# A change to a kernel

A Trainium2 kernel in raw Bass. Each change is traced through the code before it is run; then its result is given, and at the end why.

## The inputs

From the reference program:

~~~python
D_MODEL = 1024
BATCH = 1
SEQ = 1024
DEPTH = 1
HEAD_DIM = 64
Q_BLOCK = 128
EPS = 1e-6
A_HEADS = 8
A_W = A_HEADS * HEAD_DIM
B_HEADS = 8
B_W = B_HEADS * HEAD_DIM
B_Q_RANK = 256
B_KV_RANK = 128
IDX_HEADS = 8
IDX_DIM = 32
IDX_TOPK_MAX = 256
C_GROUPS = ((128, 1), (512, 4), (2048, 16))
C_HEADS_PER_GROUP = 4
C_HEADS = C_HEADS_PER_GROUP * len(C_GROUPS)
C_W = C_HEADS * HEAD_DIM
IN_WIDTHS = (A_W, A_W, A_W, A_HEADS, A_W,
             B_Q_RANK, B_KV_RANK, IDX_DIM, IDX_HEADS, B_W,
             C_W, C_W, C_W, C_W,
             D_MODEL, D_MODEL, D_MODEL)
D_IN = sum(IN_WIDTHS)
kernel_name = "hybrid_fox_dsa_dilated_gated"
F32 = jnp.float32
_drawn_inputs = setup_inputs
def setup_inputs(seed: int = 0) -> dict:
    key = jax.random.key(seed)
    ks = jax.random.split(key, 16)
    nrm = lambda k, shape, fan_in: jax.random.normal(k, shape, F32) * (fan_in ** -0.5)
    return {
        "x": jax.random.normal(ks[0], (BATCH, SEQ, D_MODEL), F32),
        "norm_g": 1.0 + 0.05 * jax.random.normal(ks[1], (DEPTH, D_MODEL), F32),
        "w_in": nrm(ks[2], (DEPTH, D_MODEL, D_IN), D_MODEL),
        "b_forget": 1.0 + 0.5 * jax.random.normal(ks[3], (DEPTH, A_HEADS), F32),
        "g_cq": 1.0 + 0.05 * jax.random.normal(ks[4], (DEPTH, B_Q_RANK), F32),
        "w_uq": nrm(ks[5], (DEPTH, B_Q_RANK, B_W), B_Q_RANK),
        "w_uq_idx": nrm(ks[6], (DEPTH, B_Q_RANK, IDX_HEADS * IDX_DIM), B_Q_RANK),
        "g_ckv": 1.0 + 0.05 * jax.random.normal(ks[7], (DEPTH, B_KV_RANK), F32),
        "w_ukv": nrm(ks[8], (DEPTH, B_KV_RANK, 2 * HEAD_DIM), B_KV_RANK),
        "w_a": nrm(ks[9], (DEPTH, A_W, D_MODEL), A_W),
        "w_b": nrm(ks[10], (DEPTH, B_W, D_MODEL), B_W),
        "w_c": nrm(ks[11], (DEPTH, C_W, D_MODEL), C_W),
        "w_o": nrm(ks[12], (DEPTH, D_MODEL, D_MODEL), D_MODEL),
        "final_g": 1.0 + 0.05 * jax.random.normal(ks[13], (D_MODEL,), F32),
    }
def setup_inputs(seed=0):
    import zlib
    import numpy as np
    out = dict(_drawn_inputs(seed))
    spreads = {}
    factors = {'g_ckv': 6.884}
    for name, (base, spread) in spreads.items():
        noise = np.random.default_rng([zlib.crc32(name.encode()), seed]).standard_normal(out[name].shape)
        drawn = base * np.exp(spread * noise) if base else spread * noise
        out[name] = __import__('jax').numpy.asarray(drawn.astype(out[name].dtype))
    for name, factor in factors.items():
        out[name] = (out[name] * factor).astype(out[name].dtype)
    return out
~~~

## The kernel

This version passes the check below. Parts that the changes do not touch are left out, as marked.

~~~python
from contextlib import ExitStack
import numpy as np
import concourse.bass as bass
from concourse import mybir
P = 128
D = 1024
T = 1024
KC = D // P
TB = T // P
HALF = 512
HD = 64
A_HEADS, B_HEADS, C_HEADS, IDX_HEADS = 8, 8, 12, 8
IDX_DIM = 32
TOPK = 256
ROUNDS = TOPK // 8
EPS = 1e-6
SCALE = HD ** -0.5
C_GROUPS = ((128, 1), (512, 4), (2048, 16))
NEG = -1e30
CAUSAL = -1e38
TAKEN = -3e38
SELECT_US = {"c": (0.9, 2.2), "c_merge": (2.0, 0.0), "a": (0.0, 3.2)}
WIDTHS = (("qa", 512), ("ka", 512), ("va", 512), ("fa", 8), ("za", 512), ("cq", 256), ("ckv", 128), ("kidx", 32),
          ("widx", 8), ("zb", 512), ("qc", 768), ("kc", 768), ("vc", 768), ("zc", 768), ("ga", D), ("gb", D), ("gc", D))
COL, at = {}, 0
# ... lines 26 to 29 left out
ALU = mybir.AluOpType
ACTF = mybir.ActivationFunctionType
RAW = 3
SPL = 3
PTS = {"a": 4, "b": 2, "c": 4}
LOW = 32
ROWS = LOW + C_HEADS
NCH = {"a": 4, "b": 4, "c": 6}
def c_slope(h):
    return float(np.float32(2.0 ** (-8.0 * (h + 1) / C_HEADS)))
def build_plan():
# ... lines 41 to 43 left out
    def use(b):
        uses[b] += 1
        return b, uses[b] - 1
    def ring():
        count["ring"] += 1
        return use(2 + count["ring"] % 2)
    def nxt(name, n=1):
        count[name] += n
        return count[name] - n
    def step(kind, **kw):
        plan.append((kind, kw))
        return kw
    later, defer = [], [False]
    def flush_later():
        while later:
            later.pop(0)()
    def tile_pieces(kind, c, src, chunks=KC, **kw):
# ... lines 61 to 87 left out
    def tile(*args, **kw):
        for _ in tile_pieces(*args, **kw):
            pass
    fill, owed = [], [0.0]
    def pump(pieces):
        owed[0] += pieces
        while owed[0] >= 1 and fill:
            owed[0] -= 1
            flush_later()
            try:
                next(fill[0])
            except StopIteration:
                fill.pop(0)
                owed[0] += 1
        if not fill:
            owed[0] = 0.0
    def flush():
        while fill:
            pump(1)
        flush_later()
# ... lines 108 to 165 left out
    def attend(br, after):
        units, before = [], {}
        for ch in range(NCH[br]):
            def v_turns(ch=ch):
                flush()
                for half in range(2):
                    tiles["V" + br, ch, half] = ring()
                    step("v_turn", br=br, ch=ch, half=half, use=tiles["V" + br, ch, half])
                fill.extend(qkv(br, ch + 1) if ch + 1 < NCH[br] else after())
# ... lines 175 to 177 left out
                def bcast(ch=ch):
                    for th in range(2):
                        for h in (2 * ch, 2 * ch + 1):
                            tiles["negc", h, th] = ring()
                            step("c_bcast", h=h, th=th, u=tiles["negc", h, th])
                before.setdefault(at, []).append(bcast)
            for b in range(TB):
                W = {0: P * min(b + 1, 2), 1: P * (b % 2 + 1), 2: P}[ch // 2] if br == "c" else P * (b + 1)
# ... lines 186 to 188 left out
    def qkv(br, ch):
        return [tile_pieces(w + br, ch, "h") for w in "qkv"]
    def share_turns(br):
        for half in range(2):
            step("share_turn", br=br, half=half, use=ring(), hs=nxt("hs"))
# ... lines 194 to 207 left out
    for th in range(2):
# ... lines 209 to 226 left out
        def project(kind, th):
            if h < IDX_HEADS:
                step(kind, h=h, th=th, u=ring(), hs=nxt("hs"))
                if kind == "i_q":
                    low[h] = count["hs"]
        beside = [lambda: project("i_q", 0), lambda: project("i_q", 1), lambda: pump(1), lambda: project("b_q", 0),
                  lambda: project("b_q", 1), lambda: None]
        for i, other in zip(range(2, TB), beside):
# ... lines 235 to 271 left out
def hybrid_layer_kernel(nc, x, norm_g, w_in, b_forget, g_cq, w_uq, w_uq_idx, g_ckv, w_ukv, w_a, w_b, w_c, w_o, final_g,
# ... lines 273 to 275 left out
    with ExitStack() as ctx:
        def sb(name, shape, dt=F32, es=ctx):
            return es.enter_context(nc.sbuf_tensor(name, shape, dt))
        def psum(name, cols):
            return ctx.enter_context(nc.psum_tensor(name, [P, cols], F32))
        def sem(name):
            return ctx.enter_context(nc.semaphore(name))
        hs = sb("hs", [P, 2, KC, T], F32R)
        w_raw = sb("w_raw", [P, RAW, 4, P])
        w_hl = sb("w_hl", [P, SPL, 2, 4, P], F32R)
        score = sb("score", [P, P * TB * (TB + 1) // 2])
        rowsT = sb("rowsT", [ROWS, T], F32R)
        sel = sb("sel", [ROWS, A_HEADS, HD], F32R)
        ident = sb("ident", [P, P])
        ident_b = sb("ident_b", [P, P], BF16)
        tri_b = sb("tri_b", [P, P], BF16)
        with ExitStack() as es:
            vb_low = sb("vb_low", [P, TB, HD], F32R, es)
        c_tables = sb("c_tables", [P, 9 * HD])
        band, pairs = c_tables[:, 0:2 * P], c_tables[:, 2 * P:3 * P]
        stat = c_tables[:, 3 * P:9 * HD].rearrange("p (g b a h) -> p g b a h", g=3, b=TB, a=2)
        gn = sb("gn", [P, KC])
        gq = sb("gq", [P, 3])
        bf = sb("bf", [A_HEADS, 1])
        wnat = sb("wnat", [P, TB, IDX_HEADS])
        den = wnat
        top8 = sb("top8", [P, 8])
        nmax = sb("nmax", [P, 8])
        ssq = sb("ssq", [P, TB])
        rstd = sb("rstd", [P, 3, TB])
        def at(kib, name, shape, dt=F32):
            with ExitStack() as es:
                if kib:
                    sb(name + "_below", [P, int(kib * 256)], F32, es)
                return sb(name, shape, dt, es)
        xn, junk = at(0, "xn", [P, TB, D]), at(36, "junk", [P, D])
        cq_hl, ckv_hl = at(0, "cq_hl", [P, 2, 2, T], F32R), at(16, "ckv_hl", [P, 2, T], F32R)
        ix_hl = at(52, "ix_hl", [P, 2, 2, IDX_HEADS, 4, IDX_DIM], F32R)
        uq_hl = at(68, "uq_hl", [P, 2, 2, B_HEADS, 2, HD], F32R)
        ukv_hl, kidx_hl = at(84, "ukv_hl", [P, 2, 3, HD], F32R), at(36, "kidx_hl", [P, T], F32R)
        c_raw = [at(k, f"c_raw{n}", [P, T]) for n, k in enumerate((28, 32, 48))]
        c_tmp, small = at(40, "c_tmp", [P, 2, T]), at(86, "small", [P, T])
        uq_raw, ix_raw = at(90, "uq_raw", [P, 2, B_HEADS, HD]), at(94, "ix_raw", [P, 2, IDX_HEADS, IDX_DIM])
        ukv_raw, ones = at(96, "ukv_raw", [P, 2, HD]), at(96.5, "ones", [P, P])
        iq_st, bq_st, relu_t = at(40, "iq_st", [P, 2, T], F32R), at(32, "bq_st", [P, T], F32R), at(86, "relu_t", [P, 2, T])
        v_st = at(48, "v_st", [P, 2, TB, HD], F32R)
        Y = {"c": at(0, "yc", [P, 6, T]), "a": at(0, "ya", [P, 4, T]), "b": at(64, "yb", [P, 4, T])}
        Q = {"c": [at(k, f"qc{k}", [P, T]) for k in (24, 36)],
             "a": [at(k, f"qa{k}", [P, 2, T], F32R) for k in (80, 16)]}
        K = {"c": [at(k, f"kc{k}", [P, T]) for k in (28, 40)],
             "a": [at(k, f"ka{k}", [P, 2, T], F32R) for k in (88, 56)]}
        V = {"c": [at(k, f"vc{k}", [P, TB, P]) for k in (32, 44)], "a": [at(k, f"va{k}", [P, TB, P]) for k in (68, 24)],
             "b": at(96, "vb", [P, TB, HD], F32R)}
        VT = {"c": at(48, "vtc", [P, T]), "a": at(72, "vta", [P, T])}
        PR = {"c": at(52, "pc", [P, 2, 2 * P]), "a": at(28, "pa", [P, 2, T]), "b": at(32, "pb", [P, 2, T])}
        PT = {"c": at(54, "ptc", [P, 4, 4, P]), "a": at(36, "pta", [P, 4, 4, P]), "b": at(40, "ptb", [P, 2, 2, 4, P], F32R)}
        bmc = at(62, "bmc", [P, 2, 2 * P])
        negc, selA = at(44, "negc", [P, 2, T]), at(52, "selA", [ROWS, A_HEADS, P], F32R)
        khb, qb, srow = at(80, "khb", [P, 2, T], F32R), at(88, "qb", [P, 2, T], F32R), at(76, "srow", [P, T])
        statT, natS = at(24, "statT", [8, 3, T]), at(36, "natS", [P, TB, 3, 2, 4])
        eS, wS, shareN = at(37, "eS", [P, 3, TB, 4]), at(38, "wS", [P, 3, TB, 4]), at(39, "shareN", [P, TB, 3, 4])
        mxS = at(40, "mxS", [P, TB, 4])
        shareC, selC = at(64, "shareC", [ROWS, T], F32R), at(68, "selC", [ROWS, C_HEADS, HD], F32R)
        YH = {"c": at(0, "ych", [P, 6, T], F32R), "a": at(0, "yah", [P, 4, T], F32R), "b": at(64, "ybh", [P, 4, T], F32R)}
        YL = {"c": at(24, "ycl", [P, 6, T], F32R), "a": at(16, "yal", [P, 4, T], F32R), "b": at(0, "ybl", [P, 4, T], F32R)}
# ... lines 341 to 344 left out
        xo_a, xo_b = at(48, "xo_a", [P, 4, D]), at(0, "xo_b", [P, 4, D])
        xo = [(xo_a if b < 4 else xo_b)[:, b % 4, :] for b in range(TB)]
        fg, junk_o = score[:, 0:D], score[:, D:2 * D]
        bank = [psum(f"bank{i}", HALF) for i in range(4)]
        slot = [psum(f"slot{i}", T) for i in range(2)]
        banks8 = [bank[0][:], bank[1][:], bank[2][:], bank[3][:], slot[0][:, 0:HALF], slot[0][:, HALF:T],
                  slot[1][:, 0:HALF], slot[1][:, HALF:T]]
        qb_dram = nc.dram_tensor("qb_scratch", [B_HEADS, P, T], F32R, kind="Internal").ap()
        kb_dram = nc.dram_tensor("kb_scratch", [P, 2, T], F32R, kind="Internal").ap()
        vb_dram = nc.dram_tensor("vb_scratch", [P, 2, TB, HD], F32R, kind="Internal").ap()
        m_dram = nc.dram_tensor("merged_scratch", [KC, P, T], F32, kind="Internal").ap()
        consts_in, fg_in, xo_in = sem("consts_in"), sem("fg_in"), sem("xo_in")
        x_in = [sem(f"x_in{i}") for i in range(TB)]
        m_stored, m_loaded = [sem(f"m_stored{i}") for i in range(2)], [sem(f"m_loaded{i}") for i in range(2)]
        pw_in = sem("pw_in")
        raw_in = [sem(f"raw_in{i}") for i in range(RAW)]
        w_high, w_low, w_used = sem("w_high"), sem("w_low"), sem("w_used")
        bank_full = [sem(f"bank_full{i}") for i in range(4)]
        bank_free = [sem(f"bank_free{i}") for i in range(4)]
        slot_full, slot_free, logit_ready = sem("slot_full"), sem("slot_free"), sem("logit_ready")
        high_ready, low_ready = sem("high_ready"), sem("low_ready")
        pool_consts, pool_causal, pool_srow = sem("pool_consts"), sem("pool_causal"), sem("pool_srow")
        ones_ready, ssq_ready, var_ready, root_ready, x_scaled = (sem(n) for n in
            ("ones_ready", "ssq_ready", "var_ready", "root_ready", "x_scaled"))
        pw_high, pw_low = sem("pw_high"), sem("pw_low")
        rms_sq, rms_var, rms_root, rms_y = sem("rms_sq"), sem("rms_var"), sem("rms_root"), sem("rms_y")
        forget_log, cum_ready, kidx_high, kidx_low = sem("forget_log"), sem("cum_ready"), sem("kidx_high"), sem("kidx_low")
        rows_zero, cum_high, cum_low = sem("rows_zero"), sem("cum_high"), sem("cum_low")
        qk_high = sem("qk_high")
        v_high, p_high = sem("v_high"), sem("p_high")
        kv_spilled, q_spilled = sem("kv_spilled"), sem("q_spilled")
        relu_used, score_done = sem("relu_used"), sem("score_done")
        bias_ready, sel_ready = sem("bias_ready"), sem("sel_ready")
        share_diff, share_exp, share_ready = sem("share_diff"), sem("share_exp"), sem("share_ready")
        z_tanh, z_mul, mixed = sem("z_tanh"), sem("z_mul"), sem("mixed")
        kv_in, qb_in = sem("kv_in"), [sem(f"qb_in{i}") for i in range(2)]
        m_high, m_low, o_full, o_free, res_ready = (sem(n) for n in ("m_high", "m_low", "o_full", "o_free", "res_ready"))
        o_ssq, o_var, o_root, out_ready, stored = (sem(n) for n in ("o_ssq", "o_var", "o_root", "out_ready", "stored"))
        act_chain, dve_chain = sem("act_chain"), sem("dve_chain")
        ended = {e: sem(f"ended_{e}") for e in ("pe", "act", "dve", "pool")}
        def full(eng, u):
            eng.wait_ge(bank_full[u[0]], u[1] + 1)
        def freed(eng, u):
            eng.wait_ge(bank_free[u[0]], u[1] + 1)
        def claim(pe, u):
            if u[1]:
                pe.wait_ge(bank_free[u[0]], u[1])
        def phase_end(eng, name, k):
            if name == "pool":
                eng.sem_inc(ended[name], 1)
            else:
                eng.drain().then_inc(ended[name], 1)
            if name != "pe":
                for other in ended:
                    if other != name:
                        eng.wait_ge(ended[other], k)
        def block_done(eng, n):
            if blocks[n]["last"]:
                full(eng, blocks[n]["done"])
            else:
                eng.wait_ge(w_used, sum(not b["last"] for b in blocks[:n + 1]))
# ... lines 406 to 409 left out
            def cols(w, col, width=P):
                return w[rows, col:col + width].rearrange("(k p) c -> p k c", p=P)
# ... lines 412 to 422 left out
        def v_tokens(br, ch, t, b):
            g = ch // 2 if br == "c" else 0
            if g == 1:
                return t.rearrange("q (x r) -> q r x", r=4)[:, b // 2, (b % 2) * P:(b % 2 + 1) * P]
            return t[:, b * P:(b + 1) * P]
        def score_of(i):
            o = P * i * (i + 1) // 2
            return score[:, o:o + P * (i + 1)]
        def heads(u):
            return (u["hh"],) if u["br"] == "b" else (0, 1)
        def logit_bias(u, hh):
            if u["br"] == "a":
                return negc[:, hh, 0:u["W"]]
            if u["br"] == "b":
                return score_of(u["b"])
            return bmc[:, hh, 0:P] if u["ch"] // 2 == 2 else bmc[:, hh, 2 * P - u["W"]:2 * P]
        def stats_of(u, hh):
            if u["br"] == "c":
                h4 = 2 * (u["ch"] % 2) + hh
                return stat[:, u["ch"] // 2, u["b"], 0, h4:h4 + 1], stat[:, u["ch"] // 2, u["b"], 1, h4:h4 + 1]
            k, h = logit_of(u, hh) % 8, 2 * u["ch"] + hh
            return nmax[:, k:k + 1], den[:, u["b"], h:h + 1]
        def logit_of(u, hh):
            return u["L"] if u["br"] == "b" else u["L"] + hh
        def slot_of(u, hh):
            if u["br"] == "b":
                return u["S"], slot[u["S"] % 2][:, 0:u["W"]]
            if u["slots"] == 2:
                return u["S"] + hh, slot[(u["S"] + hh) % 2][:, 0:u["W"]]
            return u["S"], slot[u["S"] % 2][:, hh * HALF:hh * HALF + u["W"]]
        def last_slot(u):
            return u["S"] + u.get("slots", 1) - 1
        steps = {}
        for kind, a in plan:
# ... lines 457 to 470 left out
        def turned_room(eng, grp):
            pts = PTS[info["unit_of_tp"][grp["tp"]]["br"]]
            if grp["tp"] >= pts:
                full(eng, info["unit_of_tp"][grp["tp"] - pts]["pv"])
        block = ctx.enter_context(nc.Block())
        @block.sync
        def _(sp):
            with nc.allow_non_contiguous_dma(reason="parameters, one value per partition"):
                sp.dma_start(gn[:], norm_g[0].rearrange("(k p) -> p k", p=P)).then_inc(consts_in, 16)
                sp.dma_start(gq[:, 0:2], g_cq[0].rearrange("(k p) -> p k", p=P)).then_inc(consts_in, 16)
                sp.dma_start(gq[:, 2:3], g_ckv[0].rearrange("(k p) -> p k", p=P)).then_inc(consts_in, 16)
                sp.dma_start(bf[:], b_forget[0].rearrange("(h o) -> h o", o=1)).then_inc(consts_in, 16)
            for i in range(TB):
                sp.dma_start(xn[:, i, :], x[0, i * P:(i + 1) * P, :]).then_inc(x_in[i], 16)
            sp.dma_start(uq_raw[:].rearrange("p k h d -> p k (h d)"),
                         w_uq[0].rearrange("(k p) n -> p k n", p=P)).then_inc(pw_in, 16)
            sp.dma_start(ix_raw[:].rearrange("p k h d -> p k (h d)"),
                         w_uq_idx[0].rearrange("(k p) n -> p k n", p=P)).then_inc(pw_in, 16)
            sp.dma_start(ukv_raw[:].rearrange("p a d -> p (a d)"), w_ukv[0]).then_inc(pw_in, 16)
            for n, (src, _) in enumerate(loads):
                if n >= RAW:
                    sp.wait_ge(w_low, n - RAW + 1)
                for col, ap in src:
                    if col is None:
                        dst = w_raw[:, n % RAW].rearrange("p k c -> p (k c)")
                    else:
                        dst = w_raw[:, n % RAW, 0:blocks[n]["nk"], col:col + ap.shape[2]]
                    sp.dma_start(dst, ap).then_inc(raw_in[n % RAW], 16)
            for b in range(TB):
                sp.wait_ge(out_ready, b + 1)
                sp.dma_start(out[0, b * P:(b + 1) * P, :], xo[b]).then_inc(stored, 16)
            sp.wait_ge(stored, 16 * TB)
        @block.gpsimd
        def _(pool):
            g = nc.gpsimd
            chain = [0]
            def then(ins):
                chain[0] += 1
                ins.then_inc(pool_consts, 1)
                pool.wait_ge(pool_consts, chain[0])
            then(g.memset(ident[:], 0.0))
            then(g.affine_select(ident[:], ident[:], [[-1, P]], ALU.not_equal, 1.0, base=0, channel_multiplier=1))
# ... lines 513 to 529 left out
            def load_first_sums(branches):
                for c in range(2):
                    pool.wait_ge(m_stored[c], 16 * (KC // 2) * branches)
                    pool.dma_start(ms[:, c, :], m_dram[c]).then_inc(m_loaded[c], 16)
            k = 0
            for kind, a in plan:
                if kind == "phase":
                    k += 1
                    if a["name"] == "c":
                        pool.wait_ge(kv_spilled, 32)
                        pool.wait_ge(q_spilled, 16 * B_HEADS)
                        for i in range(2, TB):
                            pool.wait_ge(score_done, i - 1)
                            m = score_of(i)[:, P * i:P * (i + 1)]
                            g.affine_select(m, m, [[-1, P]], ALU.is_ge, CAUSAL, base=0,
                                            channel_multiplier=1).then_inc(pool_causal, 1)
                    if k > 1:
                        phase_end(pool, "pool", k - 1)
                    if a["name"] == "c":
                        g.iota(srow[:], [[1, T]], base=0, channel_multiplier=-1,
                               allow_small_or_imprecise_dtypes=True).then_inc(pool_srow, 1)
                    if a["name"] == "b":
                        pool.dma_start(khb[:], kb_dram).then_inc(kv_in, 16)
                        pool.dma_start(V["b"][:], vb_dram[:, 0]).then_inc(kv_in, 16)
                        pool.dma_start(vb_low[:], vb_dram[:, 1]).then_inc(kv_in, 16)
                    if a["name"] == "b_merge":
                        load_first_sums(2)
                    if a["name"] == "o":
                        pool.dma_start(fg, final_g.rearrange("(o d) -> o d", o=1).to_broadcast([P, D])).then_inc(fg_in, 16)
                        for b in range(TB):
                            pool.dma_start(xo[b], x[0, b * P:(b + 1) * P, :]).then_inc(xo_in, 16)
                            pool.wait_ge(xo_in, 16 * (b + 1))
                elif kind == "rms_sum" and a["name"] == "cq":
                    pool.wait_ge(pw_high, 1)
                    for r in range(2):
                        ins = g.tensor_tensor(uq_hl[:, 1, :, :, r, :], uq_raw[:], uq_hl[:, 0, :, :, r, :].bitcast(F32),
# ... lines 566 to 575 left out
                elif kind == "b_k":
                    pool.wait_ge(low_ready, a["hs"] + 2)
                    pool.dma_start(kb_dram, iq_st[:]).then_inc(kv_spilled, 16)
                elif kind == "b_v":
                    freed(pool, a["u"][0])
                    pool.dma_start(vb_dram, v_st[:]).then_inc(kv_spilled, 16)
                elif kind == "b_q" and a["th"]:
                    pool.wait_ge(low_ready, a["hs"] + 1)
                    pool.dma_start(qb_dram[a["h"]], bq_st[:]).then_inc(q_spilled, 16)
                elif kind == "logits" and a["br"] == "b" and a["b"] == 0:
                    for h in ([0, 1] if a["h"] == 0 else [a["h"] + 1] if a["h"] + 1 < B_HEADS else []):
                        if h >= 2:
                            pool.wait_ge(slot_full, a["S"])
                        pool.dma_start(qb[:, h % 2, :], qb_dram[h]).then_inc(qb_in[h % 2], 16)
                    if a["h"] == 0:
                        load_first_sums(1)
# ... lines 592 to 605 left out
        def _(pe):
            def split_product(out_, wh, wl, mh, ml, start, stop):
                pe.matmul(out_, wh, mh, start=start, stop=False)
                pe.matmul(out_, wh, ml, start=False, stop=False)
                return pe.matmul(out_, wl, mh, start=False, stop=stop)
            k = 0
            for kind, a in plan:
# ... lines 613 to 643 left out
                        ins.then_inc(bank_full[th], 1)
                    elif th == 1:
                        ins.then_inc(w_used, 1)
                elif kind == "rms_sum":
                    pe.wait_ge(rms_sq, 1 if a["name"] == "cq" else 2)
                    pe.wait_ge(ones_ready, 1)
                    for th, u in enumerate(a["u"]):
                        claim(pe, u)
                        for c in range(a["n"]):
                            ins = pe.matmul(bank[u[0]][:], ones[:], c_tmp[:, c, th * HALF:(th + 1) * HALF],
                                            start=c == 0, stop=c == a["n"] - 1)
                        ins.then_inc(bank_full[u[0]], 1)
                elif kind == "natural":
                    for u in tiles["small", 0]:
                        freed(pe, u)
                    for half, u in enumerate(a["u"]):
                        claim(pe, u)
                        for j in range(4):
                            i = 4 * half + j
# ... lines 663 to 688 left out
                elif kind == "i_dots":
# ... lines 690 to 694 left out
                    W = (a["i"] + 1) * P
# ... lines 696 to 714 left out
                    pe.matmul(bank[u[0]][:], selA[:, a["h"], :], rowsT[:, th * HALF:(th + 1) * HALF],
                              start=True, stop=True).then_inc(bank_full[u[0]], 1)
                elif kind == "logits":
                    br, W = a["br"], a["W"]
                    if br != "b" and a["b"] == 0:
                        for w in "qk":
                            for u in tiles[w + br, a["ch"]]:
                                freed(pe, u)
                    if br == "b" and a["b"] == 0:
                        pe.wait_ge(kv_in, 48)
                        pe.wait_ge(qb_in[a["h"] % 2], 16 * (a["h"] // 2 + 1))
                    if last_slot(a) >= 2:
                        pe.wait_ge(slot_free, last_slot(a) - 1)
                    if br == "b":
                        o = slot[a["S"] % 2]
                        q = qb[:, a["h"] % 2, a["b"] * P:(a["b"] + 1) * P]
                        for c0 in range(0, W, HALF):
                            c1 = min(W, c0 + HALF)
                            pe.matmul(o[:, c0:c1], q, khb[:, 0, c0:c1], start=True, stop=False)
# ... lines 734 to 775 left out
                elif kind == "pv":
                    for grp in a["groups"]:
                        freed(pe, grp["use"])
                    if a["br"] != "b":
                        freed(pe, tiles["V" + a["br"], a["ch"], 1])
                    claim(pe, a["pv"])
                    n = a["W"] // P
                    first = a["b"] + 1 - n
                    if a["br"] == "c" and a["ch"] // 2 == 1:
                        first = a["b"] // 2 * 2
                    if a["br"] == "b":
                        o = bank[a["pv"][0]][0:HD, 0:P]
                        for grp in a["groups"]:
                            pt = PT["b"][:, grp["tp"] % 2]
                            for j in range(grp["nc"]):
                                c = grp["c0"] + j
                                ins = split_product(o, V["b"][:, c, :], vb_low[:, c, :], pt[:, 0, j, :], pt[:, 1, j, :],
                                                    c == 0, c == n - 1)
                    else:
                        at_part = {part: (grp["tp"] % 4, j) for grp in a["groups"] for j, part in enumerate(grp["parts"])}
                        for c in range(n):
                            for hh in range(2):
                                t, j = at_part[hh, c]
                                cols = slice(HD * hh, HD * hh + HD)
                                ins = pe.matmul(bank[a["pv"][0]][cols, 0:P], V[a["br"]][a["ch"] % 2][:, first + c, cols],
                                                PT[a["br"]][:, t, j, :], start=c == 0, stop=c == n - 1)
                    ins.then_inc(bank_full[a["pv"][0]], 1)
                elif kind == "stat_turn":
                    claim(pe, a["use"])
# ... lines 805 to 863 left out
        def _(act):
            A = nc.scalar.activation
            chain = [0]
            done = [0]
            def then(ins):
                chain[0] += 1
                ins.then_inc(act_chain, 1)
                act.wait_ge(act_chain, chain[0])
# ... lines 872 to 886 left out
            for kind, a in plan:
# ... lines 888 to 913 left out
                elif kind == "rms_sum":
# ... lines 915 to 927 left out
                    if a["name"] == "cq":
                        act.wait_ge(pw_in, 48)
                        for r in range(2):
                            A(uq_hl[:, 0, :, :, r, :], uq_raw[:], ACTF.Copy)
# ... lines 932 to 936 left out
                elif kind == "rms_norm":
                    for c in range(a["n"]):
# ... lines 939 to 941 left out
                        for th in range(2):
                            ts = slice(th * HALF, (th + 1) * HALF)
                            A(dst[:, ts], c_raw[ch][:, ts], ACTF.Copy).then_inc(high_ready, 1)
                elif kind == "forget":
                    act.wait_ge(rms_y, 3)
# ... lines 947 to 954 left out
                    act.wait_ge(rows_zero, 1)
                    A(rowsT[0:A_HEADS, :], c_raw[0][0:A_HEADS, :], ACTF.Copy).then_inc(cum_high, 1)
                    A(kidx_hl[0:32, :], small[64:96, :], ACTF.Copy)
                    A(kidx_hl[32:64, :], small[64:96, :], ACTF.Copy)
                    A(kidx_hl[64:128, :], small[64:128, :], ACTF.Copy).then_inc(kidx_high, 1)
                elif kind == "b_k":
                    for th, u in enumerate(a["u"]):
                        full(act, u)
                        A(iq_st[:, 0, th * HALF:(th + 1) * HALF], bank[u[0]][:], ACTF.Copy).then_inc(high_ready, 1)
                elif kind == "b_v":
                    u = a["u"][0]
                    full(act, u)
                    A(v_st[:, 0].rearrange("p b d -> p (b d)"), bank[u[0]][:], ACTF.Copy).then_inc(v_high, 1)
                elif kind in ("b_q", "i_q"):
                    h = a["h"]
                    th, u = a["th"], a["u"]
                    if kind == "b_q":
                        if h and th == 0:
                            act.wait_ge(q_spilled, 16 * h)
                        dst, scale = bq_st[:], SCALE * 2.0 ** (h + 1)
                    else:
                        if h < 2:
# ... lines 977 to 980 left out
                    full(act, u)
                    A(dst[:, th * HALF:(th + 1) * HALF], bank[u[0]][:], ACTF.Copy, scale=scale).then_inc(high_ready, 1)
                elif kind == "i_dots":
                    act.wait_ge(slot_full, a["S"] + 1)
                    if a["n"] >= 2:
                        act.wait_ge(relu_used, a["n"] - 1)
                    W = (a["i"] + 1) * P
# ... lines 988 to 992 left out
                        full(act, tiles["V" + br, a["c"] - 1, 1])
# ... lines 994 to 1045 left out
                elif kind == "turn":
                    for grp in a["groups"]:
# ... lines 1048 to 1051 left out
                        if a["br"] == "b":
                            A(PT["b"][:, grp["tp"] % 2, 0, 0:n, :].rearrange("p c q -> p (c q)"), bank[b][:, 0:n * P],
                              ACTF.Copy).then_inc(p_high, 1)
                        else:
                            A(PT[a["br"]][:, grp["tp"] % 4, 0:n, :].rearrange("p c q -> p (c q)"), bank[b][:, 0:n * P],
                              ACTF.Copy).then_inc(bank_free[b], 1)
                elif kind == "pv":
                    br, ch, b = a["br"], a["ch"], a["b"]
                    full(act, a["pv"])
                    if br == "b":
                        y, src = Y[br][HD * a["hh"]:HD * a["hh"] + HD, ch, :], bank[a["pv"][0]][0:HD, 0:P]
                    else:
                        y, src = Y[br][:, ch, :], bank[a["pv"][0]][:, 0:P]
                    if br == "c" and ch // 2 == 2:
                        y = y.rearrange("q (u c) -> q c u", c=16)[:, 2 * b:2 * b + 2, :]
                        src = src.rearrange("q (c u) -> q c u", c=2)
                    else:
                        y = v_tokens(br, ch, y, b)
                    A(y, src, ACTF.Copy).then_inc(bank_free[a["pv"][0]], 1)
                elif kind == "stat_turn":
                    full(act, a["use"])
# ... lines 1073 to 1079 left out
                    else:
                        y = y.rearrange("q (u c) -> q c u", c=16)[:, 8 * half:8 * half + 8, :]
                        src = src.rearrange("q (c u) -> q c u", c=8)
                    A(y, src, ACTF.Copy).then_inc(bank_free[a["use"][0]], 1)
                elif kind == "stat_back":
                    full(act, a["use"])
                    A(natS[:].rearrange("p i g a h -> p (i g a h)"), bank[a["use"][0]][:, 0:TB * 24],
                      ACTF.Copy).then_inc(bank_free[a["use"][0]], 1)
                    act.wait_ge(share_diff, 1)
                    A(eS[:], eS[:], ACTF.Exp).then_inc(share_exp, 1)
                elif kind == "share_turn":
# ... lines 1091 to 1093 left out
                    A(shares[a["br"]][0:n, a["half"] * HALF:(a["half"] + 1) * HALF], bank[a["use"][0]][0:n, :],
                      ACTF.Copy).then_inc(high_ready, 1)
                elif kind == "z":
                    br, c, th = a["br"], a["c"], a["th"]
# ... lines 1098 to 1134 left out
        def _(dve):
# ... lines 1136 to 1138 left out
            def then(ins):
                chain[0] += 1
                ins.then_inc(dve_chain, 1)
                dve.wait_ge(dve_chain, chain[0])
# ... lines 1143 to 1157 left out
            def select(us):
                credit[0] += us
                while at_round[0] < len(rounds):
                    i, r = rounds[at_round[0]]
                    cost = 2 * P * (i + 1) / 960 + 0.2
                    if credit[0] < cost:
                        return
                    credit[0] -= cost
                    at_round[0] += 1
                    if r == 0:
                        dve.wait_ge(pool_causal, i - 1)
                    then(v.max(top8[:], score_of(i)))
                    then(v.match_replace(score_of(i), top8[:], score_of(i), TAKEN))
                    if r == ROUNDS - 1:
                        then(v.tensor_scalar(score_of(i), score_of(i), 0.66 * TAKEN, NEG, ALU.is_ge, ALU.mult))
                        dve.wait_ge(pool_srow, 1)
                        then(v.scalar_tensor_tensor(score_of(i), score_of(i), float(-P * i), srow[:, 0:P * (i + 1)],
                                                    ALU.add, ALU.add))
            def low_of(dst, src, hi):
                v.tensor_tensor(dst, src, hi.bitcast(F32), ALU.subtract).then_inc(low_ready, 1)
            def zero_rows(rows):
                v.tensor_scalar(rows[:].rearrange("p (i t) -> p i t", t=P), ident[0:ROWS, :].unsqueeze(1).to_broadcast(
                    [ROWS, TB, P]), 0.0, None, ALU.mult).then_inc(rows_zero, 1)
            def spread(to, heads):
                d = to.shape[2]
                then(v.tensor_copy(to[:], ident[0:ROWS, 0:heads].unsqueeze(2).to_broadcast([ROWS, heads, d])))
                v.tensor_copy(to[LOW:LOW + heads], ident[LOW:LOW + heads, LOW:LOW + heads].unsqueeze(2).to_broadcast(
                    [heads, heads, d])).then_inc(sel_ready, 1)
            def m_split_low(cc):
                dve.wait_ge(m_high, cc + 1)
                v.scalar_tensor_tensor(hs[:, 1, cc, :], mT[:, cc, :], 0.25, hs[:, 0, cc, :].bitcast(F32), ALU.mult,
                                       ALU.subtract).then_inc(m_low, 1)
            rate = (0.0, 0.0)
            k = 0
            for kind, a in plan:
                if kind == "phase":
                    k += 1
                    if a["name"] == "b":
                        select(1e9)
                    if k > 1:
                        phase_end(dve, "dve", k - 1)
                    if a["name"] == "x":
                        v.memset(ones[:], 1.0).then_inc(ones_ready, 1)
                        dve.wait_ge(pool_consts, 2)
                        zero_rows(rowsT)
                        spread(sel, A_HEADS)
                        for th in range(2):
                            hb = slice(4 * th, 4 * th + 4)
                            dve.wait_ge(ssq_ready, th + 1)
                            v.tensor_scalar(rstd[:, 0, hb], ssq[:, hb], 1.0 / D, EPS, ALU.mult, ALU.add).then_inc(var_ready, 1)
                            dve.wait_ge(root_ready, th + 1)
                            then(v.reciprocal(rstd[:, 2, hb], rstd[:, 1, hb]))
# ... lines 1210 to 1221 left out
                elif kind == "x_turn":
# ... lines 1223 to 1225 left out
                    v.scalar_tensor_tensor(hs[:, 1, a["kc"], ts], bank[b][:], gn[:, a["kc"]:a["kc"] + 1],
                                           hs[:, 0, a["kc"], ts].bitcast(F32), ALU.mult,
                                           ALU.subtract).then_inc(bank_free[b], 1)
                    if a["hs"] == 2 * KC - 1:
                        for x_turn in steps["x_turn"]:
# ... lines 1231 to 1261 left out
                elif kind == "forget":
# ... lines 1263 to 1265 left out
                    v.tensor_tensor_scan(c_raw[0][0:A_HEADS, :], mn, c_tmp[0:A_HEADS, 0, :], 0.0, ALU.add,
                                         ALU.subtract).then_inc(cum_ready, 1)
                    dve.wait_ge(cum_high, 1)
                    v.tensor_tensor(rowsT[LOW:LOW + A_HEADS, :], c_raw[0][0:A_HEADS, :], rowsT[0:A_HEADS, :].bitcast(F32),
                                    ALU.subtract).then_inc(cum_low, 1)
                    dve.wait_ge(kidx_high, 1)
                    v.tensor_tensor(kidx_hl[64:128, :], small[64:128, :], kidx_hl[64:128, :].bitcast(F32),
                                    ALU.subtract).then_inc(kidx_low, 1)
                elif kind == "natural":
                    for half, u in enumerate(a["u"]):
                        full(dve, u)
                        v.tensor_copy(wnat[:, 4 * half:4 * half + 4, :],
                                      bank[u[0]][:].rearrange("p (j c) -> p j c", j=4)[:, :, 32:32 + IDX_HEADS]
                                      ).then_inc(bank_free[u[0]], 1)
                elif kind in ("qa", "ka"):
                    th, ts = a["th"], slice(a["th"] * HALF, (a["th"] + 1) * HALF)
                    t = (Q if kind == "qa" else K)["a"][a["c"] % 2]
                    dve.wait_ge(qk_high, a["n"] + 1)
                    v.scalar_tensor_tensor(t[:, 1, ts], bank[th][:], SCALE if kind == "qa" else 1.0, t[:, 0, ts].bitcast(F32),
                                           ALU.mult, ALU.subtract).then_inc(bank_free[th], 1)
                elif kind == "b_v":
                    dve.wait_ge(v_high, 1)
                    b = a["u"][0][0]
                    v.tensor_tensor(v_st[:, 1].rearrange("p b d -> p (b d)"), bank[b][:],
                                    v_st[:, 0].bitcast(F32).rearrange("p b d -> p (b d)"), ALU.subtract).then_inc(bank_free[b], 1)
                elif kind == "b_k":
                    for th, u in enumerate(a["u"]):
                        ts = slice(th * HALF, (th + 1) * HALF)
                        dve.wait_ge(high_ready, a["hs"] + th + 1)
                        low_of(iq_st[:, 1, ts], bank[u[0]][:], iq_st[:, 0, ts])
                    for th, u in enumerate(a["u"]):
                        dve.wait_ge(low_ready, a["hs"] + th + 1)
                        dve.sem_inc(bank_free[u[0]], 1)
                elif kind in ("b_q", "i_q"):
# ... lines 1300 to 1311 left out
                elif kind == "i_dots":
# ... lines 1313 to 1317 left out
                    else:
                        dve.wait_ge(relu_used, a["n"] - 5)
                        v.scalar_tensor_tensor(score_of(i), relu_t[:, a["n"] % 2, 0:W], w, score_of(i), ALU.mult,
                                               ALU.add).then_inc(relu_used, 1)
                    if a["h"] == IDX_HEADS - 1:
                        dve.wait_ge(relu_used, a["n"] + 1)
# ... lines 1324 to 1334 left out
                                               stats_of(a, hh)[0]).then_inc(logit_ready, 1)
                elif kind == "turn":
                    for grp in a["groups"] if a["br"] == "b" else []:
                        b, n = grp["use"][0], grp["nc"]
                        if a["br"] == "b":
                            dve.wait_ge(p_high, grp["bp"] + 1)
                            hi, lo = (PT["b"][:, grp["tp"] % 2, part, 0:n, :].rearrange("p c q -> p (c q)") for part in range(2))
                            v.tensor_tensor(lo, bank[b][:, 0:n * P], hi.bitcast(F32), ALU.subtract).then_inc(bank_free[b], 1)
                    select(rate[1])
                elif kind == "stat_back":
                    freed(dve, a["use"])
                    nm = [natS[:, :, g, 0, :] for g in range(3)]
                    dn = [natS[:, :, g, 1, :] for g in range(3)]
                    then(v.tensor_tensor(mxS[:], nm[0], nm[1], ALU.min))
                    then(v.tensor_tensor(mxS[:], mxS[:], nm[2], ALU.min))
                    for g in range(3):
                        ins = v.tensor_tensor(eS[:, g], mxS[:], nm[g], ALU.subtract)
                    ins.then_inc(share_diff, 1)
                    dve.wait_ge(share_exp, 1)
# ... lines 1354 to 1371 left out
                elif kind == "z":
# ... lines 1373 to 1375 left out
                    dve.wait_ge(z_tanh, a["zn"] + 1)
                    v.scalar_tensor_tensor(z, z, 1.0, bank[th][:], ALU.add, ALU.mult).then_inc(bank_free[th], 1)
                    freed(dve, a["u"][th])
                    sh = a["share"]
# ... lines 1380 to 1427 left out
_INS = ["x", "norm_g", "w_in", "b_forget", "g_cq", "w_uq", "w_uq_idx", "g_ckv", "w_ukv", "w_a", "w_b", "w_c", "w_o",
        "final_g"]
_OUTS = [((1, T, D), "float32")]
def kernel(**inputs):
# ... lines 1432 to 1437 left out
    for name in _INS:
        a = _np.ascontiguousarray(inputs[name])
        arrays[f"in_{name}_dram"] = a
        args.append(nc.dram_tensor(f"in_{name}_dram", a.shape, _mybir.dt.from_np(a.dtype), kind="ExternalInput").ap())
    for i, (shape, dtype) in enumerate(_OUTS):
        dt = _mybir.dt.from_np(_np.dtype(dtype))
        args.append(nc.dram_tensor(f"out_{i}_dram", shape, dt, kind="ExternalOutput").ap())
# ... lines 1445 to 1448 left out
~~~

## The check

Each version is built for the chip and then run in the instruction-level simulator with its race detector on. The run must end, and the outputs must be finite and agree with the reference within bounds. A version can fail by a data race, a semaphore race, a deadlock, NaN or inf, wrong values, a read of memory that it has not written, or a refusal by the build. The simulator fills memory that was never written with NaN and refuses most reads of bytes that still belong to an earlier tile.

## Change 1, to the kernel above

~~~diff
--- before.py
+++ after.py
@@ -290,8 +290,8 @@
         ident_b = sb("ident_b", [P, P], BF16)
         tri_b = sb("tri_b", [P, P], BF16)
         with ExitStack() as es:
-            vb_low = sb("vb_low", [P, TB, HD], F32R, es)
-        c_tables = sb("c_tables", [P, 9 * HD])
+            vb = sb("vb", [P, TB, 2, HD], F32R, es)
+        c_tables = sb("c_tables", [P, 16 * HD])
         band, pairs = c_tables[:, 0:2 * P], c_tables[:, 2 * P:3 * P]
         stat = c_tables[:, 3 * P:9 * HD].rearrange("p (g b a h) -> p g b a h", g=3, b=TB, a=2)
         gn = sb("gn", [P, KC])
@@ -316,16 +316,15 @@
         c_raw = [at(k, f"c_raw{n}", [P, T]) for n, k in enumerate((28, 32, 48))]
         c_tmp, small = at(40, "c_tmp", [P, 2, T]), at(86, "small", [P, T])
         uq_raw, ix_raw = at(90, "uq_raw", [P, 2, B_HEADS, HD]), at(94, "ix_raw", [P, 2, IDX_HEADS, IDX_DIM])
-        ukv_raw, ones = at(96, "ukv_raw", [P, 2, HD]), at(96.5, "ones", [P, P])
+        ukv_raw, ones = score[:, 28 * P:29 * P].rearrange("p (a d) -> p a d", a=2), score[:, 29 * P:30 * P]
         iq_st, bq_st, relu_t = at(40, "iq_st", [P, 2, T], F32R), at(32, "bq_st", [P, T], F32R), at(86, "relu_t", [P, 2, T])
-        v_st = at(48, "v_st", [P, 2, TB, HD], F32R)
+        v_st = at(48, "v_st", [P, TB, 2, HD], F32R)
         Y = {"c": at(0, "yc", [P, 6, T]), "a": at(0, "ya", [P, 4, T]), "b": at(64, "yb", [P, 4, T])}
         Q = {"c": [at(k, f"qc{k}", [P, T]) for k in (24, 36)],
              "a": [at(k, f"qa{k}", [P, 2, T], F32R) for k in (80, 16)]}
         K = {"c": [at(k, f"kc{k}", [P, T]) for k in (28, 40)],
              "a": [at(k, f"ka{k}", [P, 2, T], F32R) for k in (88, 56)]}
-        V = {"c": [at(k, f"vc{k}", [P, TB, P]) for k in (32, 44)], "a": [at(k, f"va{k}", [P, TB, P]) for k in (68, 24)],
-             "b": at(96, "vb", [P, TB, HD], F32R)}
+        V = {"c": [at(k, f"vc{k}", [P, TB, P]) for k in (32, 44)], "a": [at(k, f"va{k}", [P, TB, P]) for k in (68, 24)]}
         VT = {"c": at(48, "vtc", [P, T]), "a": at(72, "vta", [P, T])}
         PR = {"c": at(52, "pc", [P, 2, 2 * P]), "a": at(28, "pa", [P, 2, T]), "b": at(32, "pb", [P, 2, T])}
         PT = {"c": at(54, "ptc", [P, 4, 4, P]), "a": at(36, "pta", [P, 4, 4, P]), "b": at(40, "ptb", [P, 2, 2, 4, P], F32R)}
@@ -351,7 +350,7 @@
                   slot[1][:, 0:HALF], slot[1][:, HALF:T]]
         qb_dram = nc.dram_tensor("qb_scratch", [B_HEADS, P, T], F32R, kind="Internal").ap()
         kb_dram = nc.dram_tensor("kb_scratch", [P, 2, T], F32R, kind="Internal").ap()
-        vb_dram = nc.dram_tensor("vb_scratch", [P, 2, TB, HD], F32R, kind="Internal").ap()
+        vb_dram = nc.dram_tensor("vb_scratch", [P, TB, 2, HD], F32R, kind="Internal").ap()
         m_dram = nc.dram_tensor("merged_scratch", [KC, P, T], F32, kind="Internal").ap()
         consts_in, fg_in, xo_in = sem("consts_in"), sem("fg_in"), sem("xo_in")
         x_in = [sem(f"x_in{i}") for i in range(TB)]
@@ -371,7 +370,7 @@
         forget_log, cum_ready, kidx_high, kidx_low = sem("forget_log"), sem("cum_ready"), sem("kidx_high"), sem("kidx_low")
         rows_zero, cum_high, cum_low = sem("rows_zero"), sem("cum_high"), sem("cum_low")
         qk_high = sem("qk_high")
-        v_high, p_high = sem("v_high"), sem("p_high")
+        v_high, p_high, y_half = sem("v_high"), sem("p_high"), sem("y_half")
         kv_spilled, q_spilled = sem("kv_spilled"), sem("q_spilled")
         relu_used, score_done = sem("relu_used"), sem("score_done")
         bias_ready, sel_ready = sem("bias_ready"), sem("sel_ready")
@@ -486,7 +485,7 @@
                          w_uq[0].rearrange("(k p) n -> p k n", p=P)).then_inc(pw_in, 16)
             sp.dma_start(ix_raw[:].rearrange("p k h d -> p k (h d)"),
                          w_uq_idx[0].rearrange("(k p) n -> p k n", p=P)).then_inc(pw_in, 16)
-            sp.dma_start(ukv_raw[:].rearrange("p a d -> p (a d)"), w_ukv[0]).then_inc(pw_in, 16)
+            sp.dma_start(score[:, 28 * P:29 * P], w_ukv[0]).then_inc(pw_in, 16)
             for n, (src, _) in enumerate(loads):
                 if n >= RAW:
                     sp.wait_ge(w_low, n - RAW + 1)
@@ -550,8 +549,7 @@
                                allow_small_or_imprecise_dtypes=True).then_inc(pool_srow, 1)
                     if a["name"] == "b":
                         pool.dma_start(khb[:], kb_dram).then_inc(kv_in, 16)
-                        pool.dma_start(V["b"][:], vb_dram[:, 0]).then_inc(kv_in, 16)
-                        pool.dma_start(vb_low[:], vb_dram[:, 1]).then_inc(kv_in, 16)
+                        pool.dma_start(vb[:], vb_dram).then_inc(kv_in, 16)
                     if a["name"] == "b_merge":
                         load_first_sums(2)
                     if a["name"] == "o":
@@ -650,7 +648,7 @@
                     for th, u in enumerate(a["u"]):
                         claim(pe, u)
                         for c in range(a["n"]):
-                            ins = pe.matmul(bank[u[0]][:], ones[:], c_tmp[:, c, th * HALF:(th + 1) * HALF],
+                            ins = pe.matmul(bank[u[0]][:], ones, c_tmp[:, c, th * HALF:(th + 1) * HALF],
                                             start=c == 0, stop=c == a["n"] - 1)
                         ins.then_inc(bank_full[u[0]], 1)
                 elif kind == "natural":
@@ -721,7 +719,7 @@
                             for u in tiles[w + br, a["ch"]]:
                                 freed(pe, u)
                     if br == "b" and a["b"] == 0:
-                        pe.wait_ge(kv_in, 48)
+                        pe.wait_ge(kv_in, 32)
                         pe.wait_ge(qb_in[a["h"] % 2], 16 * (a["h"] // 2 + 1))
                     if last_slot(a) >= 2:
                         pe.wait_ge(slot_free, last_slot(a) - 1)
@@ -784,13 +782,14 @@
                     if a["br"] == "c" and a["ch"] // 2 == 1:
                         first = a["b"] // 2 * 2
                     if a["br"] == "b":
-                        o = bank[a["pv"][0]][0:HD, 0:P]
+                        o = bank[a["pv"][0]][:, 0:P]
                         for grp in a["groups"]:
                             pt = PT["b"][:, grp["tp"] % 2]
                             for j in range(grp["nc"]):
                                 c = grp["c0"] + j
-                                ins = split_product(o, V["b"][:, c, :], vb_low[:, c, :], pt[:, 0, j, :], pt[:, 1, j, :],
-                                                    c == 0, c == n - 1)
+                                both = vb[:, c].rearrange("p a d -> p (a d)")
+                                pe.matmul(o, both, pt[:, 0, j, :], start=c == 0, stop=False)
+                                ins = pe.matmul(o, both, pt[:, 1, j, :], start=False, stop=c == n - 1)
                     else:
                         at_part = {part: (grp["tp"] % 4, j) for grp in a["groups"] for j, part in enumerate(grp["parts"])}
                         for c in range(n):
@@ -964,7 +963,7 @@
                 elif kind == "b_v":
                     u = a["u"][0]
                     full(act, u)
-                    A(v_st[:, 0].rearrange("p b d -> p (b d)"), bank[u[0]][:], ACTF.Copy).then_inc(v_high, 1)
+                    A(v_st[:, :, 0, :], bank[u[0]][:].rearrange("p (b d) -> p b d", b=TB), ACTF.Copy).then_inc(v_high, 1)
                 elif kind in ("b_q", "i_q"):
                     h = a["h"]
                     th, u = a["th"], a["u"]
@@ -1059,7 +1058,10 @@
                     br, ch, b = a["br"], a["ch"], a["b"]
                     full(act, a["pv"])
                     if br == "b":
-                        y, src = Y[br][HD * a["hh"]:HD * a["hh"] + HD, ch, :], bank[a["pv"][0]][0:HD, 0:P]
+                        other = HD * (1 - a["hh"])
+                        A(Y[br][HD * a["hh"]:HD * a["hh"] + HD, ch, b * P:(b + 1) * P],
+                          bank[a["pv"][0]][other:other + HD, 0:P], ACTF.Copy).then_inc(y_half, 1)
+                        continue
                     else:
                         y, src = Y[br][:, ch, :], bank[a["pv"][0]][:, 0:P]
                     if br == "c" and ch // 2 == 2:
@@ -1197,7 +1199,7 @@
                     if k > 1:
                         phase_end(dve, "dve", k - 1)
                     if a["name"] == "x":
-                        v.memset(ones[:], 1.0).then_inc(ones_ready, 1)
+                        v.memset(ones, 1.0).then_inc(ones_ready, 1)
                         dve.wait_ge(pool_consts, 2)
                         zero_rows(rowsT)
                         spread(sel, A_HEADS)
@@ -1286,8 +1288,8 @@
                 elif kind == "b_v":
                     dve.wait_ge(v_high, 1)
                     b = a["u"][0][0]
-                    v.tensor_tensor(v_st[:, 1].rearrange("p b d -> p (b d)"), bank[b][:],
-                                    v_st[:, 0].bitcast(F32).rearrange("p b d -> p (b d)"), ALU.subtract).then_inc(bank_free[b], 1)
+                    v.tensor_tensor(v_st[:, :, 1, :], bank[b][:].rearrange("p (b d) -> p b d", b=TB),
+                                    v_st[:, :, 0, :].bitcast(F32), ALU.subtract).then_inc(bank_free[b], 1)
                 elif kind == "b_k":
                     for th, u in enumerate(a["u"]):
                         ts = slice(th * HALF, (th + 1) * HALF)
@@ -1341,6 +1343,11 @@
                             hi, lo = (PT["b"][:, grp["tp"] % 2, part, 0:n, :].rearrange("p c q -> p (c q)") for part in range(2))
                             v.tensor_tensor(lo, bank[b][:, 0:n * P], hi.bitcast(F32), ALU.subtract).then_inc(bank_free[b], 1)
                     select(rate[1])
+                elif kind == "pv" and a["br"] == "b":
+                    dve.wait_ge(y_half, a["unit"] - steps["pv"][-1]["unit"] + B_HEADS * TB)
+                    own = slice(HD * a["hh"], HD * a["hh"] + HD)
+                    y = Y["b"][own, a["ch"], a["b"] * P:(a["b"] + 1) * P]
+                    v.tensor_tensor(y, bank[a["pv"][0]][own, 0:P], y, ALU.add).then_inc(bank_free[a["pv"][0]], 1)
                 elif kind == "stat_back":
                     freed(dve, a["use"])
                     nm = [natS[:, :, g, 0, :] for g in range(3)]
~~~

### Trace

1. Hunks in order.
 - `vb_low` (2048 B per partition) becomes `vb` [P, 8, 2, 64] (4096 B), and `c_tables` grows from 576 to 1024 words.
 - `ukv_raw` and `ones` move from 96 and 96.5 KiB into `score` columns 28P to 30P.
 - `v_st` and `vb_dram` change to block-major order, with the high and low parts adjacent. `V["b"]` at 96 KiB goes.
 - A semaphore `y_half` is added.
 - The w_ukv DMA gets its target in `score`.
 - Two V loads become one, and PE's `kv_in` wait goes from 48 to 32.
 - `ones[:]` becomes `ones` in a matmul and a memset.
 - The b-branch `pv` uses a 128-column stationary and two matmuls per chunk.
 - ACT and DVE write `v_st` in the new order.
 - ACT's b `pv` copies one half and increments `y_half`. A new DVE branch adds the other half and increments `bank_free`.

2. Space, in bytes per partition.
 - Fixed tensors: hs 65536, w_raw 6144, w_hl 12288, score 18432, rowsT 4096, sel 2048, ident 512, ident_b 256, tri_b 256. Their sum is 109568.
 - c_tables now adds 4096, giving 113664. The small ones are gn 32, gq 12, bf 4, wnat 256, top8, nmax and ssq 32 each, and rstd 96, which is 496 before padding.
 - The printed `at` tensors end at 96 KiB: ix_raw 94+2, qb 88+8, ka 88+8. That is 98304.
 - The total is about 212464, against about 208 KiB. The old total was 109568+2304+496+100352 = 212720, so the peak falls by 256 B. Lines 341 to 344 are left out, and their tensors already lived under the old layout. Their base moves up by 1792 B, so one that reached 98 KiB would not fit; that cannot be formed from the printed lines.

3. Does `vb` cover exactly what follows it? Its stack closes before `c_tables` is allocated, so both start at one address and both are 4096 B. `gn` begins after them, so loading `vb` cannot hit `gn`, `gq` or `wnat`. This is why `c_tables` is 16*HD wide.

4. Is anything in `c_tables` alive when `vb` is loaded? Band and pairs occupy words 0 to 383, and stat 384 to 1535 by name only: `3 * P:9 * HD` is 384 to 575, which is 3*8*2*4 = 192 words. All are c-branch data, since `stats_of` returns `nmax` and `den` for a and b. Pool issues the load after `phase_end(pool, "pool", k - 1)`, which waits for PE, ACT and DVE to end the previous phase. The load may therefore cover all of stat.

5. `score` columns 28P to 30P. `score_of(7)` starts at P*28, so `ukv_raw` takes its first 128 columns and `ones` the next 128. `score_of(6)` ends at 28P. The first writers are SP's DMA and DVE's memset in phase x. `ones_ready` guards PE's rms_sum read, and `pw_in` 48 guards ACT's read of the weights (uq, ix and ukv, 16 each, still three DMAs).

6. Can the indexer overwrite them too soon? The printed plan runs `zip(range(2, TB), beside)`, so i = 7 is the last block. PE does its `ones` matmuls before any i_dots, ACT waits on `slot_full`, and DVE's score update follows ACT's relu. That chain orders the `ones` reads before the write. `ukv_raw` is consumed to build `ukv_hl`, which b_k and b_v need before they fill their banks. DVE's own b_k and b_v steps wait on ACT's work for those banks. The low split's exact wait lies in left-out lines.

7. Operand form. `ones` is an access pattern [P, 128], float32, step 1, legal as stationary and as memset target. The DMA target [P, 128] matches w_ukv[0] [128, 128]. `ukv_raw` stays a [P, 2, 64] view.

8. The V spill. The bank holds 512 columns in (b d) order. ACT writes `v_st[:, :, 0, :]` through the [P, 8, 64] view, DVE subtracts into `[:, :, 1, :]` after `v_high` 1, and Pool waits on `freed` before the DMA. The DRAM and `vb` shapes agree. `kv_spilled` still reaches 32.

9. `kv_in`. Increments are khb 16 and vb 16, total 32, and the only printed wait asks for 32, so it needs both in full. The Trainium skill's DMA page warns that partial counts from two DMAs on one semaphore say nothing, but a wait for the full total is sound.

10. The product. For chunk c, `both` is [128, 128]: columns 0 to 63 are V high and 64 to 127 V low. The bank's rows 0 to 63 collect Vh(ph+pl), rows 64 to 127 Vl(ph+pl). Their sum is the old three terms plus the tiny Vl·pl. Flags for n = 1: c = 0 starts on the first matmul and stops on the second. For n = 8: start at c = 0 only, stop at c = 7 only. Output is 128 columns in one bank. Per the Trainium skill's PSUM page, the start clears bits over the bank's written quadrants, now all four; the bank was claimed whole, so no other group is open there.

11. Halves. With hh = 0, ACT copies rows 64 to 127 (low) to Y rows 0 to 63, and DVE adds rows 0 to 63 (high). With hh = 1, ACT copies rows 0 to 63 (high) to Y rows 64 to 127, and DVE adds rows 64 to 127 (low). Both give the full sum. The column slice equals `v_tokens` for b. DVE has one PSUM input and one SBUF input, all starting at the same partition, and an exact in-place output.

12. `y_half` counts. There are 8*8 = 64 b-branch `pv` steps, each with one ACT increment. The last wait is 0 + 64, the first is -63 + 64 = 1, a middle one with unit 31 below the last waits 33. This needs consecutive `unit` numbers and b as the last branch. The 16 * (KC // 2) * branches waits with 1 then 2 place b third. The `unit` key itself is set in left-out lines.

13. Could the new DVE wait close a cycle? DVE at `pv` waits for ACT's copy, which waits `bank_full`. PE's `pv` needs the freed `turn` banks, whose DVE work stands earlier in the plan. Every such dependence points backwards. ACT's `continue` skips its old `bank_free` increment, and DVE supplies exactly one instead, so `claim` values hold.

14. Does ACT's read collide with DVE's read or PE's refill? DVE reads only after `y_half` fires on the copy's completion, and PE refills only after DVE's `bank_free`. The three accesses are serial, so no bank conflict remains.

15. Readers of `Y["b"]` must now follow DVE. The b merge has its own phase, and `eng.drain().then_inc(ended[name], 1)` with cross waits orders DVE's last add before it. The merge code is partly left out.

16. Weighing: counts, layouts, halves and space close on printed lines. The riskiest new access is DVE's read-modify-write of `Y["b"]`, closed by `dve.wait_ge(y_half, ...)` and the following phase barrier. Remaining doubt lies in left-out uses of `ones`, `unit` and `kv_in`. The forecast is that the version will pass.

Verdict before the run: it passes the check (chance of passing: 85 in 100).

### Result

The version passed the check. It also gave the right result on a Trainium2 chip.

## Why change 1 passed

A near version failed with a data race:

~~~text
RaceCondition: Single-core race (core 0)
WRITE(vb) without proper synchronization with prior op WRITE(wnat) which is DVE instruction #1084, but this WRITE is only synchronized with DVE instructions through #1083. The current op is SDMA packets on SWDGE queue 0 (qPoolDynamic) engines 0,1,2,3,4,5,6,7,8,9,10,11,12,13,14,15 (#19 on engine 0).
Prior Instruction I-15515 : DVE Reciprocal wait:S[slot_free]>=144 out=[dt.float32@wnat_set:[[64, 128], [1, 64]]] in=[dt.float32@wnat_set:[[64, 128], [1, 64]]]  update:S[share_ready]++1
[cut]
~~~

From that version to this one:

~~~diff
--- before.py
+++ after.py
@@ -292,5 +292,5 @@
         with ExitStack() as es:
             vb = sb("vb", [P, TB, 2, HD], F32R, es)
-        c_tables = sb("c_tables", [P, 9 * HD])
+        c_tables = sb("c_tables", [P, 16 * HD])
         band, pairs = c_tables[:, 0:2 * P], c_tables[:, 2 * P:3 * P]
         stat = c_tables[:, 3 * P:9 * HD].rearrange("p (g b a h) -> p g b a h", g=3, b=TB, a=2)
~~~

The easiest place to break is the size of `vb`. It takes 8*2*64*4 = 4096 bytes per partition, where `vb_low` took 2048. Its own `ExitStack` closes before `c_tables` is allocated, so both start at the same address. `c_tables = sb("c_tables", [P, 16 * HD])` also takes 4096 bytes, so `gn`, `gq`, `bf` and `wnat` lie beyond the end of the load `pool.dma_start(vb[:], vb_dram)`.

The near version kept `9 * HD`, which is 2304 bytes. That was enough for `vb_low`, but it leaves 1792 bytes of `vb` lying over the tensors after it, `wnat` among them. The message names exactly this pair: WRITE(vb) by the Pool-queue DMA against WRITE(wnat) by DVE's Reciprocal I-15515. `den = wnat` explains the reciprocal. The DMA is ordered only through DVE #1083, and the write is #1084. Why the phase wait does not cover #1084 lies in left-out plan lines.

With `16 * HD` the two accesses touch different bytes and need no order. The rule comes from the code's allocation order, and the message confirms it.

The trace in hindsight. The forecast was right. Step 3 decided it: equal sizes of 4096 bytes keep `vb` off `gn`, `gq` and `wnat`, the same fault that the near version shows. Step 4 is false where it says "stat 384 to 1535": the slice `3 * P:9 * HD` is words 384 to 575, as the step's own 192 words imply. Step 16 ranks the add into `Y["b"]` as the riskiest access, while the near run shows that the size of `c_tables` matters at least as much. Steps 2, 6, 12, 13 and 15 rest partly on left-out lines. The pass settles for this build the open doubts on space, on the early uses of `ones` and `ukv_raw`, on the `unit` numbering and on `kv_in`.

To carry over. When a buffer allocated in a closed scope grows over the tensor that reuses its address, compare its bytes with that tensor's bytes and list which live tensors follow, since a wait for the reused tensor's phase need not cover them.
